# A change to a kernel

A Trainium2 kernel in raw Bass. Each change is traced through the code before it is run; then its result is given, and at the end why.

## The inputs

From the reference program:

~~~python
D_MODEL = 1024
BATCH = 1
SEQ = 512
DEPTH = 1
CTX_LEN = 256
GRID_W = 64
EPS = 1e-6
MIX_WIDTH = D_MODEL
GLA_WIDTH = MIX_WIDTH // 2
DIFF_WIDTH = MIX_WIDTH - GLA_WIDTH
GLA_HEADS = 4
GLA_DV = GLA_WIDTH // GLA_HEADS
GLA_DK = GLA_DV // 2
GLA_QK = GLA_HEADS * GLA_DK
GLA_GATE_RANK = 16
GLA_GATE_NORM = 16.0
GLA_CHUNK = 64
DIFF_HEADS = 4
DIFF_DV = DIFF_WIDTH // DIFF_HEADS
DIFF_DH = DIFF_DV // 2
ROPE_BASE = 10000.0
ROPE_AXIS_DIM = DIFF_DH // 2
Q_BLOCK = 128
FFN_HIDDEN = ((8 * D_MODEL // 3 + 255) // 256) * 256
IN_SIZES = (GLA_QK, GLA_QK, GLA_WIDTH, GLA_WIDTH, 2 * GLA_GATE_RANK, DIFF_WIDTH, DIFF_WIDTH, DIFF_WIDTH)
W_IN_COLS = sum(IN_SIZES)
POOL_WINDOWS = (2, 4, 8, 16)
N_POOL_GROUPS = len(POOL_WINDOWS)
POOL_GROUP_DIM = D_MODEL // 8
POOL_W = N_POOL_GROUPS * POOL_GROUP_DIM
FOX_HEADS = 8
FOX_HEAD_DIM = 64
FOX_W = FOX_HEADS * FOX_HEAD_DIM
OFF_POOL = 0
OFF_Q = OFF_POOL + POOL_W
OFF_K = OFF_Q + FOX_W
OFF_V = OFF_K + FOX_W
OFF_F = OFF_V + FOX_W
def setup_inputs(seed=0):
    out = dict(first_inputs(seed))
    for name, value in second_inputs(seed + 1).items():
        if name != "x":
            out[name + "_2"] = value
    return out
def setup_inputs(seed=0):
    import zlib
    import numpy as np
    out = dict(_drawn_inputs(seed))
    spreads = {}
    factors = {'b_mod': 3.4,
     'norm1_g': 7.922,
     'gla_gate_bias': 7.413,
     'gla_norm_g': 8.0,
     'diff_q_norm_g': 8.0,
     'diff_k_norm_g': 8.0,
     'diff_lambda_q': 7.992,
     'diff_lambda_k': 7.442,
     'diff_norm_g': 64.0,
     'norm2_g': 7.656,
     'conv_b_2': 64.0,
     'mix_pre_g_2': 8.0,
     'mix_post_g_2': 8.0,
     'b_forget_2': 4.08,
     'pool_scale_2': 8.0,
     'w_fox_br_2': 2.722,
     'xa_pre_g_2': 8.0,
     'xa_post_g_2': 26.093,
     'mem_g_2': 8.0,
     'ffn_pre_g_2': 8.0,
     'ffn_post_g_2': 28.455}
    for name, (base, spread) in spreads.items():
        noise = np.random.default_rng([zlib.crc32(name.encode()), seed]).standard_normal(out[name].shape)
        drawn = base * np.exp(spread * noise) if base else spread * noise
        out[name] = __import__('jax').numpy.asarray(drawn.astype(out[name].dtype))
    for name, factor in factors.items():
        out[name] = (out[name] * factor).astype(out[name].dtype)
    return out
~~~

## The kernel

This version passes the check below. Parts that the changes do not touch are left out, as marked.

~~~python
import itertools
import math
from collections import namedtuple
from contextlib import ExitStack
import numpy as np
import concourse.bass as bass
from concourse import mybir
F32 = mybir.dt.float32
F32R = mybir.dt.float32r
U8 = mybir.dt.uint8
ALU = mybir.AluOpType
ACT = mybir.ActivationFunctionType
AX = mybir.AxisListType
D = 1024
S = 512
# ... lines 16 to 35 left out
def weight_plan():
    plan = []
    def add(key, w, c0, cn, k0, nk, raw=False):
        plan.append((key, w, c0, cn, k0, nk, raw))
    def mt(key, w, c0, nk, cn=128):
# ... lines 41 to 57 left out
    for half in range(2):
# ... lines 59 to 91 left out
    for half in range(2):
# ... lines 93 to 109 left out
    def wait_ge(self, sem, value):
        if value > self.met.get(id(sem), 0):
            self.met[id(sem)] = value
            self.e.wait_ge(sem, value)
Sems = namedtuple("Sems", [
# ... lines 115 to 129 left out
    "fh", "yh", "sqh", "xo0",
    "uh", "ul", "rt", "rtv", "rq",
    "qmh", "qml",
# ... lines 133 to 138 stand in the diff
    def __getitem__(self, name):
        return self.value[name]
JOBS = (["x", "ctx"] + [f"dk{i}{p}" for i in range(4) for p in "xc"] + ["h0", "h1", "dq0", "dq1", "dq2", "h2",
        "h3", "dq3", "d0", "d1", "d2", "d3", "norm2", "mixpre", "mem", "mixpost", "xapre", "xapost0", "xapost1", "ffnpre", "ffnpost0",
        "ffnpost1"])
def build(nc, ap, out):
    ctx = ExitStack()
    plan = weight_plan()
    J = {p[0]: j for j, p in enumerate(plan)}
    NU = len(plan) - 16
    job = Order(JOBS)
    with ctx:
        def sem(name):
            return ctx.enter_context(nc.semaphore(name))
        def place(name, shape, dt, at):
            with ExitStack() as own:
                own.enter_context(nc.sbuf_tensor(name + "_at", [128, at // 4], F32))
                return own.enter_context(nc.sbuf_tensor(name, [128] + list(shape), dt))
# ... lines 157 to 175 left out
        modv = fix("modv", [48, 2])
        gsv = fix("gsv", [4, 8])
        small = fix("small", [64])
        sd = fix("statd", [32])
        tots = fix("tots", [48])
        W_AT = o
        W = fix("W", [512])
        R_AT = o
        R = [fix(f"R{i}", [512]) for i in range(2)]
        tmp = [fix(f"tmp{i}", [512]) for i in range(4)]
        XT0 = o
        xT = fix("xT", [8, 512])
        raw = [fix(f"raw{i}", [1024]) for i in range(4)]
        whi = [fix(f"whi{i}", [1024], F32R) for i in range(3)]
        wlo = [fix(f"wlo{i}", [1024], F32R) for i in range(3)]
        W0 = o
        WN = 212800 - 4 - W0
        pall = ctx.enter_context(nc.psum_tensor("pall", [128, 4096], F32))
        def work(name, shape, dt, kb):
            assert kb * KB + int(np.prod(shape)) * 4 <= WN, (name, kb, WN / KB)
            return place(name, shape, dt, W0 + int(kb * KB))
        def over_x(name, shape, kb):
            return place(name, shape, F32, XT0 + kb * KB)
        def bank(b, n=512, c=0):
            return pall[:, 512 * b + c:512 * b + c + n]
# ... lines 201 to 203 left out
        def f(a):
            return a.bitcast(F32)
# ... lines 206 to 242 left out
        S_ = work("S_", [2, 2, 4, 128], F32, 106)
# ... lines 244 to 254 left out
        Kl = [work(f"Kl{i}", [768], F32R, a + 3) for i, a in enumerate((94, 72))]
        Qh = [work(f"Qh{i}", [512], F32R, a + 6) for i, a in enumerate((94, 72))]
        Ql = [work(f"Ql{i}", [512], F32R, a + 8) for i, a in enumerate((94, 72))]
        mixh = work("mixh", [8, 512], F32R, 0)
        mixl = work("mixl", [8, 512], F32R, 16)
        EB = [(work(f"e0{i}", [768], F32, a), work(f"e1{i}", [768], F32, a + 3)) for i, a in enumerate((106, 112, 82))]
        PT = [work(f"PT{i}", [6, 128], F32, a) for i, a in enumerate((88, 91, 118))]
        acc = work("acc", [512], F32, 124)
# ... lines 263 to 268 stand in the diff
        h3l = work("h3l", [8, 512], F32R, 16)
        g3h = work("g3h", [8, 512], F32R, 32)
# ... lines 271 to 317 left out
        s_raw = [sem(f"s_raw{i}") for i in range(4)]
        s_m = [sem(f"s_m{i}") for i in range(13)]
# ... lines 320 to 322 left out
                  (pinv[:, :, :], "pinv")]
        CONST = 16 * len(consts)
# ... lines 325 to 336 stand in the diff
        gd_raw = raw[J_GD % 4][:, 0:256].rearrange("p (k c) -> p k c", c=32)
        NORMS = ([("A", 2 * k + c) for k, c in FIRST] + [("n2", i) for i in range(8)] + [("mixpre", i) for i in range(8)]
                 + [("mem", i) for i in range(8)])
        nt_at = Order(NORMS)
        by_pool = {("mixpre", i) for i in range(1, 8, 2)}
        ml_at = Order([n for n in NORMS if n not in by_pool])
        mlg_at = Order([n for n in NORMS if n in by_pool])
        def norm_done(name, i):
            return (s.mlg, mlg_at[name, i]) if (name, i) in by_pool else (s.ml, ml_at[name, i])
        turned = bank(6, 8).rearrange("p (t y c) -> p y t c", t=2, c=2)
# ... lines 347 to 355 stand in the diff
        for half in range(2):
            fills += [("f1w", i) for i in range(4)] if half == 0 else []
            for j in range(11 * half + (0 if half else 2), 11 * half + 11):
                fills += [("f1g", j), ("f1u", j)]
            fills += [("f1d", half, m) for m in range(8)]
        fills += ["mixpre"] + [("zv", i) for i in range(4)] + ["zf", ("zq", 0), ("zk", 0), "ci"]
        fills += [(n, i) for i in range(1, 4) for n in ("zq", "zk")] + [("zu", i) for i in range(4)]
        fills += [("gp", 0)] + [("pw", i) for i in range(4)]
        at = {n: i % 8 for i, n in enumerate(fills)}
        parts = [("pb", 0, 0)]
# ... lines 366 to 368 left out
        for i, n in enumerate(p[:2] for p in parts if p[2] == 0):
# ... lines 370 to 372 left out
        fills = [("fb", m) for m in range(8)] + ["mem"] + [("mo", m) for m in range(8)] + ["mixpost", "xapre"] + [("mk", m) for m in range(4)]
# ... lines 374 to 379 left out
        fills = [("xo", m) for m in range(8)] + [("xoh", 6), ("xoh", 7), ("xapost", 0), ("xapost", 1), "ffnpre"]
        for half in range(2):
# ... lines 382 to 387 left out
        def ffn_bank(w, g, part, jj):
            return bank(at[w, 2 * part + jj]) if jj < 2 else bank(at[g[part], jj])
# ... lines 390 to 414 left out
        half_of = (slice(0, 256), slice(256, 512))
# ... lines 416 to 419 left out
        @block.sync
        def _(e):
# ... lines 422 to 428 stand in the diff
            for i in range(4):
                e.dma_start(xT[:, 2 * i:2 * i + 2, :], ap["x"][:, 2 * i:2 * i + 2, :]).then_inc(s_m[8 + i], 16)
            for n in range(16):
                j = NU + n
                src = ap["weights"][offs[j]:offs[j + 1]].rearrange("(p k c) -> p k c", p=128, c=256)
                e.dma_start(mod1[n][:, :, :], src).then_inc(s_m[n // 2], 16)
                if n == 7:
                    e.dma_start(cmT[:, 0:4, :], ap["ctx"][:, 0:4, :]).then_inc(s_m[12], 16)
# ... lines 437 to 444 left out
            for j in range(4, NU):
                load(j)
                for i in range(*DOT_LOADS.get(j, (0, 0))):
                    if i < 4:
                        w.wait_ge(s.mt, nt_at["A", 14])
# ... lines 450 to 454 left out
                    e.dma_start(dot_rows(i)[:, :], ap["wmod"][16 + i]).then_inc(s_m[4 + i % 4], 16)
            w.wait_ge(s.xo0, 2)
            e.dma_start(out[:, 0:2, half_of[0]], xT[:, 0:2, half_of[0]]).then_inc(s.out, 16)
            for k in range(0, 8, 2):
                w.wait_ge(s.xo, k + 2)
                e.dma_start(out[:, k:k + 2, half_of[1]], xT[:, k:k + 2, half_of[1]]).then_inc(s.out, 16)
            w.wait_ge(s.out, 16 * 8)
        @block.scalar
        def _(e):
            w = Waits(e)
            a = itertools.count(1).__next__
            table = ["silu"]
            made = [0]
            def use_exp():
                if table[0] != "exp":
                    e.preload_act_table_set("natural_log_exp_and_others")
# ... lines 471 to 488 stand in the diff
                use_exp()
                w.wait_ge(s.p_sum, k)
                if name in ("d0", "d1", "d2", "d3"):
                    e.activation(r, m, ACT.Ln, scale=1.0 / dim).then_inc(s.act, 1)
                else:
                    e.activation(r, m, ACT.Ln, bias=eps, scale=1.0 / dim).then_inc(s.act, 1)
                w.wait_ge(s.act, a())
                e.activation(r, r, ACT.Exp, scale=-0.5).then_inc(s.act, 1)
            def root_end(name, n, dim):
# ... lines 498 to 500 left out
                e.activation(W[:, 0:n], R[k % 2][:, 0:n], ACT.Square, scale=math.sqrt(0.5 / dim)).then_inc(s.root, 1)
# ... lines 502 to 517 left out
            def first_squares(ks):
                for k in ks:
                    w.wait_ge(s_m[8 + k // 2], 16)
                    e.activation(xsq[k][:, :], xT[:, k, :], ACT.Square).then_inc(s.sq, 1)
            def ctx_squares(ks):
                for k in ks:
                    w.wait_ge(*((s_m[12], 16) if k < 4 else (s.cm, 16)))
                    e.activation(csq[:, k, :], cmT[:, k, :], ACT.Square).then_inc(s.sq, 1)
            def first_hi(units):
                for k, c in units:
# ... lines 528 to 530 left out
                    e.activation((hch if c else hxh)[:, k, :], tmp[(at_ - 1) % 4][:, 0:n], ACT.Identity,
                                 bias=modv[:, k, c:c + 1]).then_inc(s.mh, 1)
# ... lines 533 to 720 left out
            def gate_silu():
                w.wait_ge(s.gq, 2 + 4)
                e.activation(rS[:, :, :], rS[:, :, :], ACT.Silu).then_inc(s.rsilu, 1)
                table[0] = "silu"
                use_exp()
# ... lines 726 to 833 left out
            e.activation(cbx2[:, :], cbx2[:, :], ACT.Silu).then_inc(s.cb, 1)
            table[0] = "silu"
            use_exp()
            for m in range(8):
                hi(J[("wo", m, 0)] + 2)
                w.wait_ge(s.xw, m + 1)
                if m == 1:
                    w.wait_ge(s.dfl, 4)
# ... lines 842 to 875 stand in the diff
                    hi(J[("f1d", half, m, 8)] + 2)
                    if half:
                        w.wait_ge(s.xw, 8 + 8 * half + m + 1)
                        if m == 1:
                            w.wait_ge(s.flo, 22)
                        square_of(1, m, xT[:, m, :])
                        e.activation(g3h[:, m, :], xT[:, m, :], ACT.Copy, scale=v("mix_pre_g_2", m)).then_inc(s.uh, 1)
            hi(J[("zv", 0)] + 2)
            root("mixpre", bank(at["mixpre"]), 512, D)
            for k in range(8):
                w.wait_ge(s.mt, nt_at["mixpre", k])
                e.activation(h3h[:, k, :], tmp[k % 4][:, :], ACT.Copy).then_inc(s.mh, 1)
# ... lines 888 to 900 left out
            e.activation(tmp[0][:, :], bank(at["zf"]), ACT.Identity, bias=bfr[:, 8:9]).then_inc(s.zfb, 1)
# ... lines 902 to 907 left out
            e.activation(tmp[1][:, :], tmp[1][:, :], ACT.Ln, bias=1.0).then_inc(s.zfl, 1)
# ... lines 909 to 1131 left out
            for half in range(2):
# ... lines 1133 to 1148 left out
                for m in range(8 if half == 0 else 6):
# ... lines 1150 to 1153 left out
                    else:
                        w.wait_ge(s.yn, 24 + m + 1)
                        if m == 1:
                            w.wait_ge(s.flo, 22 + 22)
# ... lines 1158 to 1170 left out
            for k in range(8):
                w.wait_ge(s.xs, k + 1)
                e.activation(xT[:, k, half_of[1]], bank(last_banks[k], 256), ACT.Copy).then_inc(s.xo, 1)
            for k in range(2, 8, 2):
                w.wait_ge(s.xo0, k + 2)
                e.dma_start(out[:, k:k + 2, half_of[0]], xT[:, k:k + 2, half_of[0]]).then_inc(s.out, 16)
        @block.vector
        def _(e):
            w = Waits(e)
            d = itertools.count(1).__next__
# ... lines 1181 to 1198 stand in the diff
                w.wait_ge(s.root, k)
                add = 0.0 if name in ("d0", "d1", "d2", "d3") else EPS * dim
                e.scalar_tensor_tensor(W[:, 0:n], m, add, W[:, 0:n], ALU.add, ALU.mult).then_inc(s.rsum, 1)
                w.wait_ge(s.rsum, k)
                e.scalar_tensor_tensor(r, W[:, 0:n], 1.5, r, ALU.subtract, ALU.mult, reverse0=True).then_inc(s.rstd, 1)
# ... lines 1204 to 1217 left out
            def first_mods(q):
                k = 2 * q
                w.wait_ge(s.mdt, q + 1)
                bias = v("b_mod", 0, 16).rearrange("p (y t) -> p y t", y=2)[:, :, k:k + 2].unsqueeze(3).to_broadcast([128, 2, 2, 2])
                to = modv[:, 0:16, :].rearrange("p (y t) c -> p y t c", y=2)[:, :, k:k + 2, :]
                e.tensor_tensor(to, turned, bias, ALU.add).then_inc(s.mdv, 1)
# ... lines 1224 to 1228 left out
            def first_norm(k, c):
                n = 256 if c else 512
                at_ = nt_at["A", 2 * k + c]
                w.wait_ge(s.ml, at_ - 4)
                e.scalar_tensor_tensor(tmp[(at_ - 1) % 4][:, 0:n], (cmT if c else xT)[:, k, :], gsv[:, c, k:k + 1],
                                       inv("ctx" if c else "x", n), ALU.mult, ALU.mult).then_inc(s.mt, 1)
# ... lines 1235 to 1288 left out
            def dots2(key):
                for i in range(*DOTS2[key]):
                    w.wait_ge(s_m[4 + i % 4], 16 * (i // 4 + 3))
                    w.wait_ge(s.cb, 2 if i < 16 else 3)
                    r = dot_rows(i)[:, :]
                    e.tensor_tensor_reduce(r, r, (cbx if i < 16 else cbx2)[:, :], 1.0, 0.0, ALU.mult, ALU.add,
                                           accum_out=modv[:, 16 + i, 0:1]).then_inc(s.md, 1)
            def gate(i):
                hp, z = i // 2, i % 2
                g1, g2 = G1[i % 2], G2[i % 2]
                F_ = Fc[:, z, hp, :]
# ... lines 1300 to 1303 left out
                last = win(F_)[:, :, 127]
# ... lines 1305 to 1318 left out
            def level_gaps(i):
# ... lines 1320 to 1324 left out
                F_, E_ = pr(Fc[:, 0, hp, 0:512]), pr(Fc[:, 1, hp, 0:512])
# ... lines 1326 to 1342 left out
            def mod_bias(m, n):
                w.wait_ge(s.md, m + n - 16)
                e.tensor_tensor(modv[:, m:m + n, 0], modv[:, m:m + n, 0], v("b_mod", m, n), ALU.add).then_inc(s.mod2, 1)
# ... lines 1346 to 1371 left out
            def state(i):
# ... lines 1373 to 1378 left out
                for k in range(1, 5):
                    to = own if k == 1 else S_[:, z, hp, order[k + 1], :]
# ... lines 1381 to 1578 left out
            w.wait_ge(s.mod2, 1)
            for m in range(8):
# ... lines 1581 to 1585 left out
                dots2(("wo", m, 0))
            lo(J[("f1w", 0)] + 2)
            mod_bias(24, 16)
            w.wait_ge(s.mod2, 2)
            e.scalar_tensor_tensor(gsv[:, 2, :], modv[:, 32:40, 0], 1.0, v("norm2_g", 0, 8), ALU.add,
                                   ALU.mult).then_inc(s.mod2, 1)
# ... lines 1592 to 1604 stand in the diff
                if k:
                    second_rest(k - 1)
            second_rest(7)
            def gain_rest(u0, h_, l_, gain, k):
# ... lines 1609 to 1636 stand in the diff
                                           ALU.add).then_inc(s.xw, 1)
                    if half:
# ... lines 1639 to 1641 left out
            def pre_norm(name, gain, h_, l_, units=()):
                for k in range(9):
                    if k < 8:
# ... lines 1645 to 1647 left out
                        e.scalar_tensor_tensor(tmp[k % 4][:, :], xT[:, k, :], v(gain, k), r, ALU.mult, ALU.mult).then_inc(s.mt, 1)
                    if k and (name, k - 1) not in by_pool:
                        w.wait_ge(s.mh, nt_at[name, k - 1])
                        e.tensor_tensor(l_[:, k - 1, :], tmp[(k - 1) % 4][:, :], f(h_[:, k - 1, :]), ALU.subtract).then_inc(s.ml, 1)
# ... lines 1652 to 1727 left out
            for t in range(18):
                todo = parts_of(t)
                both = (2 * t, 2 * t + 1)
# ... lines 1731 to 1987 left out
        def _(e):
# ... lines 1989 to 2079 left out
            head_low(1)
            head_low(2)
            def norm_rest(name, h_, l_):
# ... lines 2083 to 2088 stand in the diff
                    p = Pb[i % 4][:, 0:128 * (qt + 1)]
                    c = 4 * (i % 4)
                    w.wait_ge(s.drec, 32 + i + 1)
# ... lines 2092 to 2101 left out
        def _(e):
            w = Waits(e)
            freed = {b: [] for b in range(8)}
            def fill(b):
                for sem_, value in freed[b]:
                    w.wait_ge(sem_, value)
# ... lines 2108 to 2114 stand in the diff
                    j = J[key]
                    a, b = unit(j)
                    for kk in range(plan[j][5]):
                        ready(k)
                        for o_, xh, xl in outs:
                            e.matmul(o_, a[:, kk, :], xh(k), start=(k == 0), stop=False)
                            e.matmul(o_, a[:, kk, :], xl(k), start=False, stop=False)
                            mm = e.matmul(o_, b[:, kk, :], xh(k), start=False, stop=(k == nk - 1))
                        k += 1
                        if kk == plan[j][5] - 1:
                            mm.then_inc(s.used, 1)
                        if between and k in between:
                            between[k]()
# ... lines 2128 to 2141 left out
            def tokens(name, k, banks, xh, xl, ready, between=None):
                j = J[(name, k)]
                a, b = unit(j)
                for kk in range(2):
                    for i, o_ in enumerate(banks):
# ... lines 2147 to 2149 left out
                        h_, l_ = xh(k + kk, i), xl(k + kk, i)
# ... lines 2151 to 2290 left out
            def turn_keys(i):
# ... lines 2292 to 2295 left out
                for k, win_ in enumerate(windows[z][:5]):
                    to = bank(6, 128, 128 * k) if k < 4 else bank(7, 128)
# ... lines 2298 to 2301 left out
            def state(i):
# ... lines 2303 to 2307 left out
                for k, win_ in enumerate(windows[z][:5]):
                    to = bank(6, 128, 128 * k) if k < 4 else bank(7, 128)
# ... lines 2310 to 2315 left out
            def item(j):
# ... lines 2317 to 2335 left out
                if k == 0:
                    w.wait_ge(s.lmul, 7 * hp + MG)
                    for lev in range(1, MG + 1):
                        t = level_at(7 * hp + lev - 1)[2]
                        b = 64 >> (lev - 1)
                        for c in range(0, 512, 2 * b):
                            for kc_, qc in ((c, c + b), (c + b, c)):
                                for sub in range(2):
                                    p = slice(64 * sub, 64 * sub + 64)
                                    to = bank(6 + sub)[kc_ % 128:kc_ % 128 + b, qc:qc + b]
# ... lines 2346 to 2553 left out
            for m in range(3, 8):
                b = wo_bank[m]
                fill(b)
                gemm([("wo", m, 0)], [(bank(b), lambda k: mixh[:, k, :], lambda k: mixl[:, k, :])], mix_ready)
                freed[b] = [(s.xw, m + 1)]
            square_sums(0, "norm2", 7)
# ... lines 2560 to 2565 stand in the diff
                    fill(at["f1w", 0])
                    keep_clock(22, bank(at["f1w", 0]), a[:, 0, 0:128], a[:, 0, :])
# ... lines 2568 to 2579 stand in the diff
                    b = at["f1d", half, m]
                    fill(b)
                    gemm([("f1d", half, m, 0), ("f1d", half, m, 8)],
                         [(bank(b), lambda k: fh[:, k, :], lambda k: fl[:, k, :])], hidden_ready, nk=11)
# ... lines 2584 to 2607 left out
            w.wait_ge(*lo_done(J_ZF))
# ... lines 2609 to 2644 left out
            def part(g, m, k0):
                b = at[g, m]
                a, c = unit(J[(g, m, 0)])
                xh, xl, nk = (pmh, pml, 4) if g == "pb" else (h3h, h3l, 8)
# ... lines 2649 to 2889 left out
            def half_wide(n):
# ... lines 2891 to 2894 left out
                for i in range(4):
                    o_ = at["f2w", i]
# ... lines 2897 to 2902 left out
                o_ = at["ffnpre"]
# ... lines 2904 to 2928 left out
            def half_part(m, k0, sub):
# ... lines 2930 to 2932 left out
                to = half_bank[m, sub]
# ... lines 2934 to 3033 left out
    for _, w, c0, cn, k0, nk, _ in weight_plan():
# ... lines 3035 to 3060 left out
~~~

## The check

Each version is built for the chip and then run in the instruction-level simulator with its race detector on. The run must end, and the outputs must be finite and agree with the reference within bounds. A version can fail by a data race, a semaphore race, a deadlock, NaN or inf, wrong values, a read of memory that it has not written, or a refusal by the build. The simulator fills memory that was never written with NaN and refuses most reads of bytes that still belong to an earlier tile.

## Change 1, to the kernel above

~~~diff
--- before.py
+++ after.py
@@ -133,6 +133,7 @@
     "sil", "fmul", "fhi", "flo", "ca", "cv",
     "idb", "cth", "vf", "vm", "zfb", "zfl", "plt", "plh", "pll", "pm", "sg", "mr", "gadd", "meh", "mel",
 ])
+Seven = namedtuple("Seven", ["sum", "hi", "lo", "done", "copy", "add", "tsum", "thi", "tlo"])
 class Order:
     def __init__(self, names):
         self.value = {n: i + 1 for i, n in enumerate(names)}
@@ -263,6 +264,12 @@
         DG = work("DG", [512], F32, 104)
         h2h = work("h2h", [8, 512], F32R, 32)
         h2l = work("h2l", [8, 512], F32R, 48)
+        n2 = work("n2", [8, 512], F32, 92)
+        t_sum = [work(f"t_sum{i}", [4, 256], F32, 70 + 4 * i) for i in range(4)]
+        t_hi = [work(f"t_hi{i}", [4, 256], F32R, a) for i, a in enumerate((24, 16, 114))] + [h2h[:, 0:4, 256:512]]
+        t_lo = [work(f"t_lo{i}", [4, 256], F32R, a) for i, a in enumerate((28, 20, 118))] + [h2l[:, 0:4, 256:512]]
+        t_bias = tots[:, 0:4]
+        w_sum = [work(f"w_sum{i}", [512], F32, a) for i, a in enumerate((108, 122))]
         fh = work("fh", [11, 512], F32R, 64)
         fl = work("fl", [11, 512], F32R, 86)
         h3h = work("h3h", [8, 512], F32R, 0)
@@ -325,12 +332,56 @@
         offs = [0]
         for (_, _, _, cn, _, nk, _) in plan:
             offs.append(offs[-1] + 128 * cn * nk)
+        seven = Seven(s_m[0], s_m[1], s_m[2], s_m[3], s_m[8], s_m[9], s_m[10], s_m[11], s_m[12])
+        begun = Seven(32, 32, 32, 32, 16, 16, 16, 16, 16)
+        PAIRS = range(20)
+        RUN = (J[("f1g", 2, 0)], J[("f1g", 11, 0)])
+        RUN_END = (J[("f1d", 0, 0, 0)], J[("f1d", 1, 0, 0)])
+        RUN_P = (0, 63, 140)
+        paired = {J[(g, q + 2, 0)] for q in PAIRS for g in ("f1g", "f1u")}
+        nth = [j + 1 - sum(1 for i in paired if i < j) for j in range(len(plan))]
+        def slot(j):
+            if j < RUN[0]:
+                return j % 3
+            if j < RUN[1]:
+                return (j - RUN_END[0] + RUN[0] + 2) % 3
+            return (j - RUN_END[1] + slot(RUN[1] - 3)) % 3
+        def part_slot(p):
+            r = int(p >= RUN_P[1])
+            return (p - RUN_P[r] + 2 * slot(RUN[r] - 3)) % 6
+        def factor(p):
+            h = part_slot(p)
+            c = slice(512 * (h % 2), 512 * (h % 2) + 512)
+            return whi[h // 2][:, c], wlo[h // 2][:, c]
+        def part_free(p):
+            r = int(p >= RUN_P[1])
+            n = p - RUN_P[r]
+            return (s.used, nth[RUN[r] - 3 + n // 2]) if n < 6 else (seven.done, begun.done + p - 5)
+        def slot_free(j):
+            for r in range(2):
+                if RUN_END[r] <= j < RUN_END[r] + 3:
+                    return seven.done, begun.done + 1 + max(p for p in range(RUN_P[r], RUN_P[r + 1]) if part_slot(p) // 2 == slot(j))
+            return s.used, nth[j - 3] if j >= 3 else 0
+        def raw_free(j):
+            if j in paired:
+                q = (j - RUN[0]) // 2 if j < RUN[1] else 9 + (j - RUN[1]) // 2
+                u = (j - RUN[j >= RUN[1]]) % 2
+                return seven.lo, begun.lo + 7 * q + 6 + u
+            return lo_done(j)
+        def pair_raw(q):
+            return [raw[J[(g, q + 2, 0)] % 4] for g in ("f1g", "f1u")]
+        def pair_landed(q):
+            return [(s_raw[j % 4], 16 * (j // 4 + 1)) for j in (J[("f1g", q + 2, 0)], J[("f1u", q + 2, 0)])]
+        def part_source(q, i):
+            g, u_ = pair_raw(q)
+            return (g[:, 0:512], g[:, 512:1024], w_sum[q % 2][:, :], g[:, 0:512], u_[:, 0:512], g[:, 512:1024],
+                    u_[:, 512:1024])[i]
         def lo_done(j):
-            return s.lo_v, j + 1
+            return s.lo_v, nth[j]
         def cols(j):
             return plan[j][3] * plan[j][5]
         J_ZF = J[("zf",)]
-        zf_h, zf_l = [t[J_ZF % 3].rearrange("p (k g c) -> p k g c", k=8, c=8) for t in (whi, wlo)]
+        zf_h, zf_l = [t[slot(J_ZF)].rearrange("p (k g c) -> p k g c", k=8, c=8) for t in (whi, wlo)]
         zf_raw = raw[J_ZF % 4][:, 0:64].rearrange("p (k c) -> p k c", c=8).unsqueeze(2).to_broadcast([128, 8, 16, 8])
         J_GD = J[("gd", 0)]
         gd_w = whi[J_GD % 3].rearrange("p (k g c) -> p k g c", k=8, c=32)
@@ -347,9 +398,10 @@
         xsq = [tmp[0], tmp[1], tmp[2], tmp[3], acc, W, R[0], R[1]]
         DOTS2 = {("gqk", 6): (0, 4), ("gd", 0): (4, 8), ("gv", 0): (8, 12), ("gv", 2): (12, 16)}
         DOTS2 |= {("wo", m, 0): (16 + m, 17 + m) for m in range(8)}
-        DOTS2 |= {("f1u", 3 + m, 0): (24 + m, 25 + m) for m in range(8)}
+        DOTS2 |= {("f1d", 0, m, 0): (24 + m, 25 + m) for m in range(8)}
         DOT_LOADS = {6: (0, 4), 7: (4, 8), 8: (8, 12), 9: (12, 16), J["wo", 6, 0]: (16, 20), J["wo", 7, 0]: (20, 21)}
-        DOT_LOADS |= {J["f1w", 2 * k]: (21 + k, 22 + k) for k in range(3)} | {J["f1g", 2 + m, 0]: (24 + m, 25 + m) for m in range(8)}
+        DOT_LOADS |= {J["f1w", 2 * k]: (21 + k, 22 + k) for k in range(3)} | {J["f1g", 2 + m, 0]: (24 + m, 25 + m) for m in range(4)}
+        DOT_LOADS |= {J["f1d", 0, 3 + m, 0]: (28 + m, 29 + m) for m in range(4)}
         def dot_rows(i):
             return (mraw if i < 16 else mraw2 if i < 24 else mraw3)[i % 4]
         fills = []
@@ -422,7 +474,7 @@
             w = Waits(e)
             def load(j):
                 if j >= 4:
-                    w.wait_ge(*lo_done(j - 4))
+                    w.wait_ge(*raw_free(j - 4))
                 src = ap["weights"][offs[j]:offs[j + 1]].rearrange("(p n) -> p n", p=128)
                 e.dma_start(raw[j % 4][:, 0:cols(j)], src).then_inc(s_raw[j % 4], 16)
             e.dma_start(ident[:, :], ap["ident"]).then_inc(s.cc, 16)
@@ -471,18 +523,20 @@
                     table[0] = "exp"
             def hi(upto):
                 for j in range(made[0], min(upto + 1, NU)):
+                    if j in paired:
+                        break
                     w.wait_ge(s_raw[j % 4], 16 * (j // 4 + 1))
-                    w.wait_ge(s.used, j - 2)
+                    w.wait_ge(*slot_free(j))
                     if j == J_GD:
                         e.activation(gd_w[:, :, 0:3, :], gd_raw.unsqueeze(2).to_broadcast([128, 8, 3, 32]),
                                      ACT.Copy).then_inc(s.hi, 1)
                     elif j == J_ZF:
                         e.activation(zf_h, zf_raw, ACT.Copy).then_inc(s.hi, 1)
                     else:
-                        e.activation(whi[j % 3][:, 0:cols(j)], raw[j % 4][:, 0:cols(j)], ACT.Copy).then_inc(s.hi, 1)
+                        e.activation(whi[slot(j)][:, 0:cols(j)], raw[j % 4][:, 0:cols(j)], ACT.Copy).then_inc(s.hi, 1)
                     made[0] = j + 1
             def used(key):
-                w.wait_ge(s.used, J[key] + 1)
+                w.wait_ge(s.used, nth[J[key]])
             def root_start(name, m, n, dim):
                 k = job[name]
                 r = R[k % 2][:, 0:n]
@@ -842,34 +896,97 @@
                 square_of(0, m, xT[:, m, :])
             hi(J[("f1w", 0)] + 2)
             root("norm2", bank(7), 512, D)
-            def split_norm(name, h_, bias=None):
-                for k in range(8):
-                    w.wait_ge(s.mt, nt_at[name, k])
-                    if bias is None:
-                        e.activation(h_[:, k, :], tmp[k % 4][:, :], ACT.Copy).then_inc(s.mh, 1)
-                    else:
-                        e.activation(h_[:, k, :], tmp[k % 4][:, :], ACT.Identity, bias=bias(k)).then_inc(s.mh, 1)
-            split_norm("n2", h2h, lambda k: modv[:, 24 + k, 0:1])
+            for k in range(8):
+                w.wait_ge(s.mt, nt_at["n2", k])
+                e.activation(h2h[:, k, :], n2[:, k, :], ACT.Identity, bias=modv[:, 24 + k, 0:1]).then_inc(s.mh, 1)
+            def part_hi(q, i):
+                p = 7 * q + i
+                w.wait_ge(*part_free(p))
+                if i in (0, 1, 6):
+                    w.wait_ge(*pair_landed(q)[i // 6])
+                else:
+                    w.wait_ge(seven.sum, begun.sum + 4 * q + (2, 3, 1, 4)[i - 2])
+                e.activation(factor(p)[0], part_source(q, i), ACT.Copy).then_inc(seven.hi, 1)
+            def pair_copy(q, i):
+                chain, both = bank(at["f1u", q + 2], 256), bank(at["f1g", q + 2], 256, 256)
+                w.wait_ge(seven.done, begun.done + 7 * q + (1, 3, 4, 5)[i])
+                if q:
+                    w.wait_ge(seven.add, begun.add + 3 * q - 3 + (1, 3, 2, 2)[i])
+                to = (W[:, 0:256], W[:, 256:512], R[0][:, 0:256], R[0][:, 256:512])[i]
+                e.activation(to, both if i == 2 else chain, ACT.Copy).then_inc(seven.copy, 1)
+            def t_high(i):
+                w.wait_ge(seven.tsum, begun.tsum + i + 1)
+                if i == 0 or i == 3:
+                    if i:
+                        used(("f1w", 6))
+                    e.activation(t_hi[i][:, :, :], t_sum[i][:, :, :], ACT.Copy).then_inc(seven.thi, 1)
+                    return
+                if i == 2:
+                    w.wait_ge(s.mod2, 4)
+                for k in range(4):
+                    e.activation(t_hi[i][:, k, :], t_sum[i][:, k, :], ACT.Identity,
+                                 bias=modv[:, 28 + k, 0:1] if i == 1 else t_bias[:, k:k + 1]).then_inc(seven.thi, 1)
+            def gate_silu(jj):
+                if jj >= 2:
+                    w.wait_ge(seven.add, begun.add + 3 * (jj - 2) + 3)
+                    e.activation(tmp[jj % 2][:, :], tmp[jj % 2][:, :], ACT.Silu).then_inc(s.sil, 1)
+                else:
+                    used(("f1w", 6))
+                    e.activation(tmp[jj % 2][:, :], bank(at["f1w", jj]), ACT.Silu).then_inc(s.sil, 1)
+            def hidden_hi(jj):
+                w.wait_ge(s.fmul, jj + 1)
+                if jj == 3:
+                    w.wait_ge(seven.tlo, begun.tlo + 10)
+                if jj == 11:
+                    used(("f1d", 0, 7, 8))
+                e.activation(fh[:, jj % 11, :], tmp[2 + jj % 2][:, :], ACT.Copy).then_inc(s.fhi, 1)
             for half in range(2):
-                for jj in range(11 * half, 11 * half + 11):
-                    j = jj - 11 * half
-                    if jj == 0:
-                        hi(J[("f1w", 6)] + 2)
-                        used(("f1w", 6))
-                    if jj >= 2:
-                        hi(J[("f1g", jj, 0)] + 2)
-                        used(("f1g", jj, 0))
-                    w.wait_ge(s.fmul, jj - 1)
-                    if jj == 0:
-                        w.wait_ge(s.ml, ml_at["n2", 7])
-                    e.activation(tmp[jj % 2][:, :], ffn_bank("f1w", ("f1g", "f1u"), 0, jj), ACT.Silu).then_inc(s.sil, 1)
-                    table[0] = "silu"
-                    if jj >= 2:
-                        hi(J[("f1u", jj, 0)] + 2)
-                    w.wait_ge(s.fmul, jj + 1)
-                    if jj == 11:
-                        used(("f1d", 0, 7, 8))
-                    e.activation(fh[:, j, :], tmp[2 + jj % 2][:, :], ACT.Copy).then_inc(s.fhi, 1)
+                first, last = ((0, 8), (9, 19))[half]
+                if half == 0:
+                    hi(J[("f1w", 6)])
+                    e.preload_act_table_set("silu_and_others")
+                    t_high(0)
+                table[0] = "silu"
+                for q in range(first, last + 1):
+                    part_hi(q, 0)
+                    if q >= first + 2:
+                        hidden_hi(q)
+                    if q > first:
+                        pair_copy(q - 1, 1)
+                    if q == 1:
+                        hidden_hi(0)
+                    part_hi(q, 1)
+                    if q == 0:
+                        t_high(1)
+                        t_high(2)
+                    if q > first:
+                        pair_copy(q - 1, 2)
+                    if q == 1:
+                        hidden_hi(1)
+                    part_hi(q, 2)
+                    if q > first:
+                        pair_copy(q - 1, 3)
+                    part_hi(q, 3)
+                    part_hi(q, 4)
+                    part_hi(q, 5)
+                    if q > first:
+                        gate_silu(q - 1 + 2)
+                    pair_copy(q, 0)
+                    part_hi(q, 6)
+                    if q == 0:
+                        t_high(3)
+                        gate_silu(0)
+                        gate_silu(1)
+                made[0] = RUN_END[half]
+                hidden_hi(last + 1)
+                pair_copy(last, 1)
+                pair_copy(last, 2)
+                hi(RUN_END[half])
+                pair_copy(last, 3)
+                hi(RUN_END[half] + 1)
+                gate_silu(last + 2)
+                hi(RUN_END[half] + 2)
+                hidden_hi(last + 2)
                 if half:
                     use_exp()
                 for m in range(8):
@@ -1181,18 +1298,20 @@
             made = [0]
             def lo(upto):
                 for j in range(made[0], min(upto + 1, NU)):
-                    w.wait_ge(s.hi, j + 1)
+                    if j in paired:
+                        break
+                    w.wait_ge(s.hi, nth[j])
                     n = cols(j)
                     if j == J_GD:
                         e.tensor_tensor(gd_w[:, :, 3, :], gd_raw, f(gd_w[:, :, 0, :]), ALU.subtract).then_inc(s.lo_v, 1)
                     elif j == J_ZF:
                         e.tensor_tensor(zf_l, zf_raw, f(zf_h), ALU.subtract).then_inc(s.lo_v, 1)
                     else:
-                        e.tensor_tensor(wlo[j % 3][:, 0:n], raw[j % 4][:, 0:n], f(whi[j % 3][:, 0:n]),
+                        e.tensor_tensor(wlo[slot(j)][:, 0:n], raw[j % 4][:, 0:n], f(whi[slot(j)][:, 0:n]),
                                         ALU.subtract).then_inc(s.lo_v, 1)
                     made[0] = j + 1
             def used(key):
-                w.wait_ge(s.used, J[key] + 1)
+                w.wait_ge(s.used, nth[J[key]])
             def newton(name, m, n, dim):
                 k = job[name]
                 r = R[k % 2][:, 0:n]
@@ -1592,13 +1711,12 @@
             newton("norm2", bank(7), 512, D)
             def second_norm(k):
                 r = inv("norm2")
-                w.wait_ge(s.ml, ml_at["n2", k] - 4 if k >= 4 else 0)
                 w.wait_ge(s.xw, k + 1)
                 w.wait_ge(s.mod2, 3)
-                e.scalar_tensor_tensor(tmp[k % 4][:, :], xT[:, k, :], gsv[:, 2, k:k + 1], r, ALU.mult, ALU.mult).then_inc(s.mt, 1)
+                e.scalar_tensor_tensor(n2[:, k, :], xT[:, k, :], gsv[:, 2, k:k + 1], r, ALU.mult, ALU.mult).then_inc(s.mt, 1)
             def second_rest(k):
                 w.wait_ge(s.mh, nt_at["n2", k])
-                e.scalar_tensor_tensor(h2l[:, k, :], tmp[k % 4][:, :], modv[:, 24 + k, 0:1], f(h2h[:, k, :]), ALU.add,
+                e.scalar_tensor_tensor(h2l[:, k, :], n2[:, k, :], modv[:, 24 + k, 0:1], f(h2h[:, k, :]), ALU.add,
                                        ALU.subtract).then_inc(s.ml, 1)
             for k in range(8):
                 second_norm(k)
@@ -1609,28 +1727,118 @@
                 w.wait_ge(s.uh, u0 + k + 1)
                 e.scalar_tensor_tensor(l_[:, k, :], xT[:, k, :], v(gain, k), f(h_[:, k, :]), ALU.mult,
                                        ALU.subtract).then_inc(s.ul, 1)
+            def pair_sum(q, i):
+                g, u_ = pair_raw(q)
+                s2 = w_sum[q % 2][:, :]
+                if i == 0:
+                    for landed in pair_landed(q):
+                        w.wait_ge(*landed)
+                    m = e.tensor_tensor(u_[:, 0:512], g[:, 0:512], u_[:, 0:512], ALU.subtract)
+                elif i == 1:
+                    w.wait_ge(seven.sum, begun.sum + 4 * q + 1)
+                    m = e.tensor_tensor(s2, u_[:, 512:1024], u_[:, 0:512], ALU.subtract)
+                elif i == 2:
+                    w.wait_ge(seven.sum, begun.sum + 4 * q + 2)
+                    m = e.tensor_tensor(g[:, 0:512], s2, g[:, 0:512], ALU.add)
+                else:
+                    w.wait_ge(seven.sum, begun.sum + 4 * q + 2)
+                    m = e.tensor_tensor(g[:, 512:1024], g[:, 512:1024], s2, ALU.subtract)
+                m.then_inc(seven.sum, 1)
+            def part_lo(q, i):
+                p = 7 * q + i
+                w.wait_ge(seven.hi, begun.hi + p + 1)
+                h_, l_ = factor(p)
+                e.tensor_tensor(l_, part_source(q, i), f(h_), ALU.subtract).then_inc(seven.lo, 1)
+            def pair_add(q, i):
+                jj = q + 2
+                b = at["f1g", jj]
+                w.wait_ge(seven.copy, begun.copy + 4 * q + (1, 4, 2)[i])
+                if i == 1:
+                    m = e.tensor_tensor(tmp[2 + jj % 2][:, 256:512], R[0][:, 0:256], R[0][:, 256:512], ALU.add)
+                else:
+                    c = half_of[i // 2]
+                    w.wait_ge(seven.done, begun.done + 7 * q + (2, 0, 6)[i])
+                    m = e.tensor_tensor(tmp[jj % 2][:, c], bank(b)[:, c], W[:, c], ALU.add)
+                m.then_inc(seven.add, 1)
+            def pair_mul(q):
+                jj = q + 2
+                t, sl = tmp[2 + jj % 2], tmp[jj % 2]
+                w.wait_ge(s.sil, jj + 1)
+                w.wait_ge(seven.add, begun.add + 3 * q + 2)
+                e.tensor_tensor(t[:, 256:512], sl[:, 256:512], t[:, 256:512], ALU.mult)
+                w.wait_ge(seven.done, begun.done + 7 * q + 7)
+                e.tensor_tensor(t[:, 0:256], sl[:, 0:256], bank(at["f1u", jj], 256), ALU.mult).then_inc(s.fmul, 1)
+            def hidden_lo(jj):
+                w.wait_ge(s.fhi, jj + 1)
+                e.tensor_tensor(fl[:, jj % 11, :], tmp[2 + jj % 2][:, :], f(fh[:, jj % 11, :]), ALU.subtract).then_inc(s.flo, 1)
+            def t_low(i):
+                if i == 0 or i == 3:
+                    w.wait_ge(seven.thi, begun.thi + (1, 0, 0, 10)[i])
+                    if i:
+                        used(("f1w", 6))
+                    e.tensor_tensor(t_lo[i][:, :, :], t_sum[i][:, :, :], f(t_hi[i][:, :, :]), ALU.subtract).then_inc(seven.tlo, 1)
+                    return
+                for k in range(4):
+                    w.wait_ge(seven.thi, begun.thi + 4 * i - 2 + k)
+                    e.scalar_tensor_tensor(t_lo[i][:, k, :], t_sum[i][:, k, :], modv[:, 28 + k, 0:1] if i == 1 else t_bias[:, k:k + 1],
+                                           f(t_hi[i][:, k, :]), ALU.add, ALU.subtract).then_inc(seven.tlo, 1)
             for half in range(2):
-                for jj in range(11 * half, 11 * half + 11):
-                    j = jj - 11 * half
-                    if jj == 0:
-                        lo(J[("f1w", 6)] + 2)
-                    if jj >= 2:
-                        lo(J[("f1g", jj, 0)] + 2)
-                        lo(J[("f1u", jj, 0)] + 2)
-                    if 3 <= jj <= 10:
-                        dots2(("f1u", jj, 0))
-                    used(("f1u", jj, 0) if jj >= 2 else ("f1w", 6))
-                    w.wait_ge(s.sil, jj + 1)
-                    t = tmp[2 + jj % 2][:, :]
-                    w.wait_ge(s.flo, jj - 1)
-                    e.tensor_tensor(t, tmp[jj % 2][:, :], ffn_bank("f1w", ("f1g", "f1u"), 1, jj), ALU.mult).then_inc(s.fmul, 1)
-                    w.wait_ge(s.fhi, jj + 1)
-                    e.tensor_tensor(fl[:, j, :], t, f(fh[:, j, :]), ALU.subtract).then_inc(s.flo, 1)
+                first, last = ((0, 8), (9, 19))[half]
                 if half == 0:
-                    mod_bias(40, 8)
-                    w.wait_ge(s.mod2, 4)
+                    e.tensor_tensor(t_bias, modv[:, 28:32, 0], modv[:, 24:28, 0], ALU.subtract).then_inc(s.mod2, 1)
+                    lo(J[("f1w", 6)])
+                pair_sum(first, 0)
+                if half == 0:
+                    t_low(0)
+                for q in range(first, last + 1):
+                    part_lo(q, 0)
+                    pair_sum(q, 1)
+                    if q > first:
+                        pair_add(q - 1, 0)
+                    part_lo(q, 1)
+                    if q == 1:
+                        hidden_lo(0)
+                    pair_sum(q, 2)
+                    pair_sum(q, 3)
+                    if q == 0:
+                        t_low(1)
+                        t_low(2)
+                    part_lo(q, 2)
+                    if q >= first + 2 or q == 1:
+                        hidden_lo(q)
+                    part_lo(q, 3)
+                    if q > first:
+                        pair_add(q - 1, 1)
+                    part_lo(q, 4)
+                    if q > first:
+                        pair_add(q - 1, 2)
+                    if q < last:
+                        pair_sum(q + 1, 0)
+                    part_lo(q, 5)
+                    if q > first:
+                        pair_mul(q - 1)
+                    part_lo(q, 6)
+                    if q == 0:
+                        t_low(3)
+                        for jj in range(2):
+                            w.wait_ge(s.sil, jj + 1)
+                            e.tensor_tensor(tmp[2 + jj][:, :], tmp[jj][:, :], bank(at["f1w", 2 + jj]), ALU.mult).then_inc(s.fmul, 1)
+                made[0] = RUN_END[half]
+                pair_add(last, 0)
+                hidden_lo(last + 1)
+                pair_add(last, 1)
+                lo(RUN_END[half])
+                pair_add(last, 2)
+                lo(RUN_END[half] + 1)
+                pair_mul(last)
+                lo(RUN_END[half] + 2)
+                hidden_lo(last + 2)
                 for m in range(8):
                     lo(J[("f1d", half, m, 8)] + 2)
+                    if half == 0:
+                        dots2(("f1d", 0, m, 0))
+                        mod_bias(40 + m, 1)
+                        w.wait_ge(s.mod2, 5 + m)
                     used(("f1d", half, m, 8))
                     w.wait_ge(s.xw, 8 + 8 * half)
                     e.scalar_tensor_tensor(xT[:, m, :], bank(at["f1d", half, m]), modv[:, 40 + m, 0:1], xT[:, m, :], ALU.mult,
@@ -2083,6 +2291,13 @@
                 for k in range(1, 8, 2):
                     w.wait_ge(s.mh, nt_at[name, k])
                     e.tensor_tensor(l_[:, k, :], tmp[k % 4][:, :], f(h_[:, k, :]), ALU.subtract).then_inc(s.mlg, 1)
+            w.wait_ge(s.mt, nt_at["n2", 7])
+            e.tensor_tensor(t_sum[0][:, :, :], n2[:, 0:4, 256:512], n2[:, 0:4, 0:256], ALU.subtract).then_inc(seven.tsum, 1)
+            w.wait_ge(seven.tsum, begun.tsum + 1)
+            e.tensor_tensor(t_sum[1][:, :, :], n2[:, 4:8, 256:512], t_sum[0][:, :, :], ALU.subtract).then_inc(seven.tsum, 1)
+            e.tensor_tensor(t_sum[2][:, :, :], n2[:, 4:8, 256:512], n2[:, 0:4, 256:512], ALU.subtract).then_inc(seven.tsum, 1)
+            w.wait_ge(seven.tsum, begun.tsum + 2)
+            e.tensor_tensor(t_sum[3][:, :, :], n2[:, 4:8, 0:256], t_sum[1][:, :, :], ALU.subtract).then_inc(seven.tsum, 1)
             norm_rest("mixpre", h3h, h3l)
             for i, h, qt in fox_units:
                 if i in fox_pool:
@@ -2108,7 +2323,7 @@
             def unit(j):
                 _, _, _, cn, _, nk, _ = plan[j]
                 w.wait_ge(*lo_done(j))
-                return [t[j % 3][:, 0:cn * nk].rearrange("p (k c) -> p k c", c=cn) for t in (whi, wlo)]
+                return [t[slot(j)][:, 0:cn * nk].rearrange("p (k c) -> p k c", c=cn) for t in (whi, wlo)]
             def gemm(keys, outs, ready, nk=8, between=None):
                 k = 0
                 for key in keys:
@@ -2560,6 +2775,31 @@
             def second_ready(k):
                 w.wait_ge(s.ml, ml_at["n2", k])
             h2 = (lambda k: h2h[:, k, :], lambda k: h2l[:, k, :])
+            block_of = lambda k, c: (h2h[:, k:k + 4, c], h2l[:, k:k + 4, c])
+            moving = (block_of(0, half_of[0]), block_of(4, half_of[0]), (t_hi[1], t_lo[1]), (t_hi[0], t_lo[0]), (t_hi[2], t_lo[2]), block_of(4, half_of[1]), (t_hi[3], t_lo[3]))
+            def seven_products(q):
+                jj = q + 2
+                bg, bu = at["f1g", jj], at["f1u", jj]
+                chain, c11, c12 = bank(bu, 256), bank(bg, 256), bank(bg, 256, 256)
+                fill(bg)
+                fill(bu)
+                for i, o_ in enumerate((chain, c11, chain, c12, chain, c12, chain)):
+                    p = 7 * q + i
+                    a, b = factor(p)
+                    w.wait_ge(seven.lo, begun.lo + p + 1)
+                    w.wait_ge(seven.tlo, begun.tlo + (0, 0, 5, 1, 9, 0, 10)[i])
+                    if i in (2, 4, 5, 6):
+                        w.wait_ge(seven.copy, begun.copy + 4 * q + {2: 1, 4: 2, 5: 3, 6: 4}[i])
+                    xh, xl = moving[i]
+                    for k in range(4):
+                        c = slice(128 * k, 128 * k + 128)
+                        goes_on = i in (2, 4, 5, 6)
+                        e.matmul(o_, a[:, c], xh[:, k, :], start=(k == 0 and not goes_on), stop=False, skip_group_check=goes_on)
+                        e.matmul(o_, a[:, c], xl[:, k, :], start=False, stop=False, skip_group_check=goes_on)
+                        mm = e.matmul(o_, b[:, c], xh[:, k, :], start=False, stop=(k == 3), skip_group_check=goes_on)
+                    mm.then_inc(seven.done, 1)
+                freed[bg] = [(seven.add, begun.add + 3 * q + 3)]
+                freed[bu] = [(s.fmul, jj + 1)]
             for half in range(2):
                 if half == 0:
                     a, _ = unit(J["f1w", 0])
@@ -2568,12 +2808,8 @@
                     wide("f1w", [at["f1w", i] for i in range(4)], *h2, second_ready)
                     for i in range(4):
                         freed[at["f1w", i]] = [((s.sil, s.fmul)[i // 2], i % 2 + 1)]
-                for jj in range(2 if half == 0 else 11, 11 * half + 11):
-                    for i, g in enumerate(("f1g", "f1u")):
-                        b = at[g, jj]
-                        fill(b)
-                        gemm([(g, jj, 0)], [(bank(b),) + h2], second_ready)
-                        freed[b] = [((s.sil, s.fmul)[i], jj + 1)]
+                for q in range(9 * half, 9 + 11 * half):
+                    seven_products(q)
                 def hidden_ready(k):
                     w.wait_ge(s.flo, 11 * half + k + 1)
                 for m in range(8):
~~~

### Trace

1. The hunks in order.
- `Seven`: names nine semaphores.
- New buffers (KB offsets): `n2` 92–108; `t_sum` 70–86; `t_hi` 24, 16, 114 and `h2h[:, 0:4, 256:512]`; `t_lo` 28, 20, 118 and `h2l[:, 0:4, 256:512]`; `t_bias` in `tots`; `w_sum` 108, 122.
- `seven` reuses `s_m[0..3]` and `s_m[8..12]`; adds `nth`, `slot`, `part_slot`, `part_free`, `slot_free`, `raw_free`.
- Dots 24–31 move to `f1d`; loads 28–31 move later.
- `load` waits on `raw_free`.
- Scalar `hi` and `used` use `slot` and `nth`.
- Scalar FFN loop replaced.
- Vector `lo` and `used` likewise; `second_norm` writes `n2` and drops a wait.
- Vector FFN loop replaced; `mod_bias` per column.
- GpSimd writes `t_sum`.
- Tensor `unit` uses `slot`; `seven_products` replaces two gemms.

2. Is the reuse of `s_m` sound? The first engine increments on them: `seven.sum` is `s_m[0]` from Vector, `seven.tsum` is `s_m[10]` from GpSimd, `seven.copy` is `s_m[8]` from Scalar. Each was a DMA semaphore before. `mod1[n]` raises `s_m[n // 2]` twice, so `s_m[0..3]` reach 32. `x` and `ctx` raise `s_m[8..12]` once, so 16. These match `begun`. `s_m[4..7]` stay with the dots. The DMA counts were waited for at the start (`first_squares`, `ctx_squares`), long before the FFN, so the new waits such as `begun.sum + 1 = 33` can only be met by the new increments. The DMA page of the Trainium skill, "DMA: Bandwidth & Descriptors", says to dedicate a semaphore to a DMA and that it must be 0 at first DMA use. The second part holds; the first is broken. Whether the builder refuses the mix is not shown.

3. Is the algebra right? Write g0, g1, u0, u1 for the weight halves along k, and B11, B21, B12, B22 for `h2` by k half and token half. The sums are u0' = g0−u0, s2 = u1−u0', g0' = s2+g0, g1' = g1−s2. Without bias: T0 = B12−B11, T1 = B22−T0, T2 = B22−B12, T3 = B21−T1.
- Bias: T0 has none, T1 has b2 (`modv[28+k]`), T2 has b2−b1 (`t_bias`), T3 has none. All agree with `t_high`.
- P0 = g0·B11; c11 = g1·B21 + copy0 gives gate on the first half.
- s2 = u1−g0+u0. The chain after i=2 is g0B11 + s2(B22−B12+B11) (copy1). Then c12 = g0'·T0 (copy2), with g0' = u1+u0.
- Test against the Winograd form: S1 = A21+A22 pairs with B12−B11, and S2 = S1−A11. Here s2 = u0+u1−g0 = S2 and g0' = u0+u1 = S1. S3 = g0−u0, S4 = g1−S2.
- i=4 adds S3·T2 to the chain (copy3). copy2+copy3 gives C22 = u on the second half.
- i=5 adds S4·B22 to c12; adding copy1 gives C12.
- i=6 adds u1·T3 to the chain, where T3 = B21−T1, which gives C21.
The values agree.

4. Do the PSUM written-bits survive? c12 starts at i=3 in bank bg and clears c11's bits; c11 is finished by then. i=5 continues c12 with no start between. The chain owns bank bu alone. Accumulation is intact.

5. Is there a PSUM bank conflict in bg? `pair_add(q, 0)` on Vector reads `bank(b)[:, 0:256]` after `copy >= 4q+1` and `done >= 7q+2`. The tensor engine writes c12 in the same bank at i=3 and i=5, and Scalar reads c12 in `pair_copy(q, 2)`. In Vector's order, `pair_add(q-1, 0)` stands after `part_lo(q, 0)` and `pair_sum(q, 1)` of the next pair. `part_lo(q, 0)` waits for `part_hi(q, 0)`, which waits on `part_free(p)`: `done >= p−5 = 7q−5 = 7(q−1)+2`. So at that time only products 0 and 1 of pair q−1 are known done. Product 3 of q−1 waits on `seven.lo`, `seven.tlo` and, through product 2, `copy >= 4(q−1)+1`. None of these follows `pair_add(q-1, 0)`. Product 5 waits for copy count 3, that is `pair_copy(q-1, 2)`.

6. Running q−1 = 1 on Scalar: `pair_copy(1, 2)` waits `done >= 11` and `add >= 3−3+2 = 2`, an add of pair 0. `pair_add(1, 0)` is add number 4. So neither product 3, nor product 5, nor Scalar's read of c12 is ordered with Vector's read of c11 in bank bg. For q−1 = 0 there is no add wait at all. The bytes differ (columns 0–255 against 256–511). The page "PSUM — Partial Sum Buffer" of the Trainium skill states that two engines on one bank and quadrant collide even on disjoint columns, reads against reads included. Are bg and bu distinct? They take consecutive indices mod 8, so yes. No printed line closes this, on every pair.

7. Timing of that overlap. With six part slots the splitters run about five products ahead. `pair_add(q-1, 0)` then fires shortly after `done = 7(q−1)+2`, while products 2 and 3 run, twelve matmuls each. An overlap in time with product 3 is likely. Whether the detector tracks PSUM by bank or by byte is not printed; the check lists a bank conflict among data races.

8. Chain bank bu. Copy0 waits done+1, and product 2 waits copy+1. Copy1 waits done+3, and product 4 waits copy+2. Copy3 waits done+5, and product 6 waits copy+4. `pair_mul` waits done+7. This bank is fully ordered.

9. Raw buffers written in place. `pair_sum(q, 2)` overwrites g0 after `part_lo(q, 0)` on the same engine, which waited for `part_hi(q, 0)`. `pair_sum(q, 3)` overwrites g1 after `part_lo(q, 1)`. Both are same-engine write-after-read pairs without a semaphore wait on `seven.lo`. The Vector queue is FIFO, and the measured hazard is for read-after-write. `raw_free` gives 7q+6 for g (last read i=5) and 7q+7 for u (i=6), both correct.

10. `W` and `R[0]` reuse. Copy0 waits add 3q−2, copy1 add 3q, copies 2 and 3 add 3q−1. The add order is 0, 1, 2, reading W-low, R, W-high: the counts match. The first write `pair_copy(0, 1)` follows `t_high`, itself after the norm.

11. Deadlock at q=0? Scalar `t_high(1)` needs tsum 2 from GpSimd, which needs `s.mt` for n2 7; Vector gives it earlier. `t_high(2)` needs mod2 4, the `t_bias` op. Product 2 waits copy0, and Scalar issues `pair_copy(0, 0)` after `part_hi(0, 5)`, whose slot waits only on `s.used`. `part_hi(0, 6)` needs done 1. Product 4 of q needs `pair_copy(q, 1)`, issued after `part_hi(q+1, 0)` (done 7q+2). `part_hi(q+1, 1)` needs 7q+3, and `part_hi(q+1, 2)` 7q+4; `part_hi(q+1, 3)` needs 7q+5, after copy 1. No cycle appears.

12. Overlaps in SBUF. `fh[3]` starts at 70 KB over `t_sum[0]`, guarded by `tlo >= 10`. `fl[3]` at 92 KB over `n2` follows `fhi`, after tsum 4. `t_hi[3]` overwrites `h2h` after `used(("f1w", 6))`, and B12 is no moving operand. `t_hi` and `t_lo` at 16–32 KB cover `mixl`, whose gemms finished before `xw`. The readers of `tots` and the place of `mraw3` are left out.

13. mod2 counts: 4 after `t_bias`, 5+m after `mod_bias(40+m, 1)`, which waits md 25+m. Consistent.

14. Weighing. The algebra, counts and chain bank close. The one open fault from printed lines is bank bg, where Vector's read of c11 is unordered with the tensor writes and Scalar's read of c12, first at pair 0. It fails if conflicts are judged per bank, as the PSUM page requires. The mixed use of DMA semaphores is a lesser risk. The forecast is a data race.

Verdict before the run: it fails with a data race (chance of passing: 42 in 100).

### Result

The version failed with a data race.

~~~text
PsumBankConflict: PSUM bank conflict (core 0): DVE READ(pall) and the earlier PE WRITE(pall) both use PSUM bank 4, partitions 0-31, and nothing orders them: the earlier instruction is PE instruction #2025 and engine DVE is only synchronized with PE instructions through #2001.
Prior Instruction I-9486 :  PE Matmult out=[dt.float32@pall_set+2304:[[4096, 128], [1, 256]]] in=[dt.float32r@t_hi0_set+768:[[1024, 128], [1, 256]], dt.float32r@wlo2_set+896:[[1024, 128], [1, 128]]] start_tensor_calc=False stop_tensor_calc=True tile_size=(128, 128) tile_position=(0, 0)  update:S[s_m3]++1
Current Instruction I-4396 : DVE TensorTensor wait:S[s_m3]>=34 out=[dt.float32@tmp0_set:[[512, 128], [1, 256]]] in=[dt.float32@pall_set+2048:[[4096, 128], [1, 256]], dt.float32@W_set:[[512, 128], [1, 256]]] op=AluOpType.add  update:S[s_m9]++1
~~~

## Trying a fix

Steps 5 and 6 found this: DVE's add waiting `s_m3` >= 34 is `pair_add(0, 0)`, reading c11 at `pall`+2048. PE's write at +2304, moving `t_hi0`, is product 3 on bank 4's other half. A repair must order product 3, product 5 and `pair_copy(q, 2)` before that read; waiting for product 5 does all three.

~~~diff
--- before.py
+++ after.py
@@ -1758,5 +1758,5 @@
                 else:
                     c = half_of[i // 2]
-                    w.wait_ge(seven.done, begun.done + 7 * q + (2, 0, 6)[i])
+                    w.wait_ge(seven.done, begun.done + 7 * q + (6, 0, 6)[i])
                     m = e.tensor_tensor(tmp[jj % 2][:, c], bank(b)[:, c], W[:, c], ALU.add)
                 m.then_inc(seven.add, 1)
@@ -1794,6 +1794,4 @@
                     part_lo(q, 0)
                     pair_sum(q, 1)
-                    if q > first:
-                        pair_add(q - 1, 0)
                     part_lo(q, 1)
                     if q == 1:
@@ -1809,4 +1807,5 @@
                     part_lo(q, 3)
                     if q > first:
+                        pair_add(q - 1, 0)
                         pair_add(q - 1, 1)
                     part_lo(q, 4)
~~~

Count 7q+6 puts products 3 and 5 before the c11 read, and product 5 already follows Scalar's c12 copy. The next use of the bank waits for all three adds. The add order stays 0, 1, 2, so no count moves. No cycle appears: product 5 needs only copies and splits issued earlier. Remaining risks are faults the first stop hid: `pair_mul`'s first half without its own increment, `mraw3`'s place, and values. Chance of passing: 77 in 100.

The patched version passed the check.

The run confirms the repair in the check, though not on a chip: the patch cures the fault. The try's "must" was too strict: the read has to be ordered with product 3, product 5 and `pair_copy(q, 2)`, and it may come before all three as well as after them. It gives up the c11 read overlapping products 2 to 5; a separate PSUM bank for c12 would have kept it, at the price of a new bank rotation. Moving the add was not tested apart from the longer wait, so its need is unproven. The forecast's doubts about `pair_mul`, `mraw3` and values raised nothing in this check.

## Why change 1 failed

The rule is in the message, which names two engines that use one bank and quadrant (bank 4, partitions 0-31) with nothing to order them, and in the Trainium skill, "PSUM — Partial Sum Buffer": two engines that access one bank and quadrant at the same time collide even on disjoint columns. Before the change each gemm had its bank to itself, and readers waited on `used(...)` first.

A chip would be harmed whenever the accesses overlap: that page reports error status 1004 and wrong reads (not run).

The trace in hindsight. Steps 5 and 6 decided it. The message settles step 7's question: between two engines, the detector judges PSUM accesses by bank and quadrant (here bank 4, partitions 0-31), not by byte. The patched version still reuses `s_m`, so step 2's doubt falls for builder and simulator.

Two details are false. Step 7 says that the check lists a bank conflict among data races; the printed check names no bank conflict. Step 10 calls `pair_copy(0, 1)` the first write; the first is `pair_copy(0, 0)`, which also follows `t_high(1)` and `t_high(2)`. Step 2 also credits too much to `first_squares` and `ctx_squares`: as printed, of `s_m` they wait on `s_m[8..12]` only, and no printed line waits for the DMA counts of `s_m[0..3]`.

Step 9 closed on FIFO order. The patched version leaves `pair_sum` as it was and passes, so the check raised nothing on those write-after-read pairs in this kernel; that does not show that FIFO order covers them, and it is no measurement of a chip. Step 12 rested partly on left-out lines, and the pass shows no fault there.

To carry over. When a change packs two matmul outputs into one PSUM bank, check every Vector or Scalar access to either half against all accesses by other engines to that bank and quadrant. A wait that covers only the half being accessed does not order it with the other half.
